# A change to a kernel

A Trainium2 kernel in raw Bass. Each change is traced through the code before it is run; then its result is given, and at the end why.

## The inputs

From the reference program:

~~~python
D_MODEL = 1024
BATCH = 1
SEQ = 512
DEPTH = 1
DEC_BATCH = 8
DEC_SEQ = 8
PAST_LEN = 2048
PAGE_SIZE = 128
D_MIX = D_MODEL
A_HEADS = 4
A_DK = 128
A_DV = 128
A_WIDTH = A_HEADS * A_DV
B_HEADS = 8
B_DH = 64
B_WIDTH = B_HEADS * B_DH
IDX_HEADS = 16
IDX_DIM = 64
TOPK_MAX = 256
ROPE_THETA = 500000.0
B_ROT = B_DH // 4
IDX_ROT = IDX_DIM // 4
HGRN_CHUNK = 64
Q_BLOCK = 128
LN_EPS = 1e-5
ALPHA = (2.0 * DEPTH) ** 0.25
BETA = (8.0 * DEPTH) ** -0.25
IN_WIDTHS = (A_HEADS * A_DK, A_HEADS * A_DK, A_WIDTH, A_WIDTH,
             B_WIDTH, B_WIDTH, B_WIDTH, B_WIDTH,
             IDX_HEADS * IDX_DIM, IDX_DIM, IDX_HEADS)
IN_OFFSETS = tuple(sum(IN_WIDTHS[: i + 1]) for i in range(len(IN_WIDTHS) - 1))
D_IN = sum(IN_WIDTHS)
kernel_name = "hymba_hgrn2_dsa_deepnorm_step"
_drawn_inputs = setup_inputs
def setup_inputs(seed: int = 0) -> dict:
    key = jax.random.key(seed)
    ks = jax.random.split(key, 16)
    n_pages = PAST_LEN // PAGE_SIZE
    n_used = DEC_BATCH * n_pages
    n_pool = (n_used * 5) // 4
    f32 = jnp.float32
    nrm = lambda k, shape, s: s * jax.random.normal(k, shape, f32)
    page_table = jax.random.permutation(ks[0], n_pool)[:n_used].reshape(DEC_BATCH, n_pages).astype(jnp.int32)
    return {
        "x_prompt": nrm(ks[1], (BATCH, SEQ, D_MODEL), 1.0),
        "x_sample": nrm(ks[2], (DEC_BATCH, DEC_SEQ, D_MODEL), 1.0),
        "cache_k": nrm(ks[3], (n_pool, DEPTH, PAGE_SIZE, B_HEADS, B_DH), 1.0),
        "cache_v": nrm(ks[4], (n_pool, DEPTH, PAGE_SIZE, B_HEADS, B_DH), 1.0),
        "cache_kidx": nrm(ks[5], (n_pool, DEPTH, PAGE_SIZE, IDX_DIM), 1.0),
        "state_hgrn": nrm(ks[6], (DEPTH, DEC_BATCH, A_HEADS, A_DK, A_DV), 0.5),
        "page_table": page_table,
        "w_in": nrm(ks[7], (DEPTH, D_MODEL, D_IN), D_MODEL ** -0.5),
        "hgrn_lb_logits": nrm(ks[8], (DEPTH + 1, A_HEADS * A_DK), 0.5),
        "hgrn_norm_g": 1.0 + nrm(ks[9], (DEPTH, A_DV), 0.02),
        "idx_norm_g": 1.0 + nrm(ks[10], (DEPTH, IDX_DIM), 0.02),
        "idx_norm_b": nrm(ks[11], (DEPTH, IDX_DIM), 0.02),
        "w_out": nrm(ks[12], (DEPTH, D_MIX, D_MODEL), BETA * D_MIX ** -0.5),
        "ln_g": 1.0 + nrm(ks[13], (DEPTH, D_MODEL), 0.02),
        "ln_b": nrm(ks[14], (DEPTH, D_MODEL), 0.02),
    }
def setup_inputs(seed=0):
    import zlib
    import numpy as np
    out = dict(_drawn_inputs(seed))
    spreads = {}
    factors = {'cache_k': 3.409,
     'cache_v': 2.709,
     'cache_kidx': 2.885,
     'hgrn_norm_g': 23.886,
     'idx_norm_b': 2.765,
     'ln_g': 7.447,
     'ln_b': 7.844}
    for name, (base, spread) in spreads.items():
        noise = np.random.default_rng([zlib.crc32(name.encode()), seed]).standard_normal(out[name].shape)
        drawn = base * np.exp(spread * noise) if base else spread * noise
        out[name] = __import__('jax').numpy.asarray(drawn.astype(out[name].dtype))
    for name, factor in factors.items():
        out[name] = (out[name] * factor).astype(out[name].dtype)
    return out
~~~

## The kernel

This version passes the check below. Parts that the changes do not touch are left out, as marked.

~~~python
from contextlib import ExitStack
import numpy as np
import concourse.bass as bass
from concourse import mybir
ALU = mybir.AluOpType
ACT = mybir.ActivationFunctionType
F32 = mybir.dt.float32
BF16 = mybir.dt.bfloat16
I32 = mybir.dt.int32
U8 = mybir.dt.uint8
AX = mybir.AxisListType
P = 128
D = 1024
SEQ = 512
NSEQ, NNEW = 8, 8
NS = NSEQ * NNEW
TOK = SEQ + NS
NT = SEQ // P
KC = D // P
HA = 4
HB, DH = 8, 64
HI = 16
PAGE, NPG = 128, 16
PAST = PAGE * NPG
W2 = HB * DH
LS = PAST + NS
TOPK_P, TOPK_S = min(256, SEQ // 4), min(256, (PAST + NNEW) // 4)
# ... lines 28 to 32 left out
TAKEN = -3.0e38
MASKED = -1.0e30
LEVELS = [0, 1, 2, 4, 8, 16, 32]
CH = 64
# ... lines 37 to 39 left out
def shape_constants():
# ... lines 41 to 53 left out
    tri = (k <= q)
# ... lines 55 to 57 left out
    own = (sq // NNEW == sk // NNEW) & (sk % NNEW <= sq % NNEW)
# ... lines 59 to 79 left out
class Tally:
    def __init__(self, eng, sem, n=0):
        self.eng, self.sem, self.n = eng, sem, n
    def add(self, ins):
        ins.then_inc(self.sem, 1)
        self.n = self.n + 1
    def wait(self):
        self.eng.wait_ge(self.sem, self.n)
    def link(self, ins):
        self.add(ins)
        self.wait()
def hybrid_step(nc, x_prompt, x_sample, cache_k, cache_v, cache_kidx, state_hgrn, page_table,
# ... lines 92 to 99 left out
    with ExitStack() as ctx:
        def sb(name, shape, dt=F32):
            return ctx.enter_context(nc.sbuf_tensor(name, shape, dt))
        def sem(name):
            return ctx.enter_context(nc.semaphore(name))
# ... lines 105 to 108 left out
        tri = sb("tri", [P, 3, P])
        own = sb("own", [NS, 3, NS])
# ... lines 111 to 126 left out
        bias_s = sb("bias_s", [NS, LS], BF16)
        small = sb("small", [P, 192])
        gn = sb("gn", [P, P])
        wbuf = sb("wbuf", [P, 2, KC, 512])
        ARENA = 25600
        arena = sb("arena", [P, ARENA])
        at = [0]
        def carve(n):
            a = at[0]
            at[0] += n
            assert at[0] <= ARENA, at[0]
            return arena[:, a:a + n]
        psum = ctx.enter_context(nc.psum_tensor("banks", [P, 8, 512], F32))
# ... lines 140 to 146 left out
        relu_p = carve(4 * 512).rearrange("p (b n) -> p b n", b=4)
        kiwi = carve((NT + 1) * 80).rearrange("p (t n) -> p t n", n=80)
# ... lines 149 to 154 left out
        LOADED = 13256
        assert at[0] <= LOADED, at[0]
        at[0] = LOADED
        relu_s = [carve(PAST) for _ in range(2)]
        kxT = [carve(PAST // 2) for _ in range(2)]
        qis = carve(NSEQ * P).rearrange("p (s h q) -> p s h q", s=NSEQ, h=HI)
        w_all = carve(NS)
# ... lines 162 to 169 stand in the diff
        table = relu_s[1][:, 0:NSEQ * NPG].bitcast(I32)
        table_f, picked = relu_s[1][:, 128:256], relu_s[1][:, 256:384]
        base16 = relu_s[1][:, 384:400]
        best = small[:, 96:128].rearrange("p (a n) -> p a n", a=4)
        xin = arena[:, ARENA - 5 * D:ARENA].rearrange("p (t n) -> p t n", n=D)
        assert at[0] <= ARENA
# ... lines 176 to 182 left out
        proj, proj_ev = sem("proj"), sem("proj_ev")
        var_ok, std_ok, kin_ok = sem("var_ok"), sem("std_ok"), sem("kin_ok")
        act_own, dve_own, pool_own = sem("act_own"), sem("dve_own"), sem("pool_own")
        roped = sem("roped")
# ... lines 187 to 191 left out
        bias_ok, sp_ok = sem("bias_ok"), sem("sp_ok")
        kidx_in, kidx_tr, kidx_ev = sems("kidx_in", NSEQ), sem("kidx_tr"), sem("kidx_ev")
        table_in, rows_ok, wk_in = sem("table_in"), sem("rows_ok"), sem("wk_in")
        kw, kw_out = sem("kw"), sem("kw_out")
        wseq_ok, rel, relu_ok, comb, rel_n, relun_ok, comb_n = (sem("wseq_ok"), sem("rel"), sem("relu_ok"), sem("comb"),
# ... lines 197 to 203 stand in the diff
        ROWS = [P] * NT + [NS]
        GROUPS = [(G_KI, 80), (G_QI, 512), (G_QI + 512, 512), (G_VB, 512), (G_KB, 512), (G_QB, 512), (G_GB, 512),
                  (G_IA, 512), (G_GA, 512)]
        WB = (0, 1, 0, 1, 0, 1, 0, 0, 0)
        WCOUNT = (0, 1, 1, 2, 2, 3, 3, 3 + KC, 3 + 2 * KC)
# ... lines 209 to 213 left out
        TB = 4
        CB = 6
# ... lines 216 to 218 left out
        EARLY = [(1, NT), (1, QT0), (2, NT), (1, QT0 + 1)]
        LATER = tiles(1, QT0 + 2, NT) + tiles(2, QT0, NT)
        ORDER = EARLY + LATER + tiles(3, 0, NT + 1) + tiles(4, 0, NT + 1) + [(5, NT)] + tiles(5, 0, NT)
        SLOT = {x: n for n, x in enumerate(ORDER)}
        FIRST_TILE = {g: [x for x in ORDER if x[0] == g][0] for g in range(1, GB_)}
        LAST_TILE = {g: [x for x in ORDER if x[0] == g][-1] for g in range(1, GB_)}
        ROPED_QI = 1 + 1 + NT - QT0
        ROPED_Q = {t: ROPED_QI + NT + 1 + (SLOT[5, t] - SLOT[5, NT]) + 1 for t in range(NT + 1)}
# ... lines 227 to 229 left out
        STORES = 3 * (NT + 1) * 16
# ... lines 231 to 243 left out
        w_f = [carve(KC * P).rearrange("p (c n) -> p c n", c=KC) for _ in range(2)]
        q32 = carve(2 * W2)
        assert at[0] <= SCORES
        at[0] = SCORES
        v_buf = [carve(4 * W2).rearrange("p (g n) -> p g n", n=W2) for _ in range(2)]
        masks = carve(W2).bitcast(BF16)
# ... lines 250 to 256 stand in the diff
        qbd = ga[:, NT]
        qdiag = [ga[:, 2 + a].rearrange("p (e b q) -> p e b q", e=16, b=4) for a in range(2)]
        q32_v = q32.rearrange("p (t e c) -> p t e c", t=2, e=16)
        seq = [small[:, a:a + 32] for a in (0, 160)]
# ... lines 261 to 267 left out
        k_in, v_in = sems("k_in", 2), sems("v_in", 2)
# ... lines 269 to 272 left out
        turned_new, diag_ok, qdiag_ok = sem("turned_new"), sem("diag_ok"), sem("qdiag_ok")
# ... lines 274 to 276 left out
        qbd_ok, banks_ok = sem("qbd_ok"), sem("banks_ok")
# ... lines 278 to 282 left out
        NG = 4 * NSEQ
# ... lines 284 to 300 left out
        def page_loads(e, cache, buf, arrived, n):
            for i in range(4):
                pg = e.value_load(pages[0:1, 4 * n + i:4 * n + i + 1], min_val=0, max_val=NPAGES - 1)
                e.dma_start(buf[n % 2][:, i, :],
                            cache[bass.ds(pg, 1), 0].rearrange("a p h d -> p (a h d)")).then_inc(arrived[n % 2], 16)
        def load_masks(e, a, groups):
            for b in groups:
# ... lines 308 to 316 stand in the diff
        assert at[0] <= LOADED
        at[0] = LOADED
# ... lines 319 to 358 left out
        KEY_BANKS = ((4, 5), (0, 1))
        OUT_BANKS = (2, 3, 6, 7)
# ... lines 361 to 420 left out
        with nc.Block() as block:
            @block.sync
            def _(sp):
# ... lines 424 to 430 left out
                for dst, src in ((sameq, c_sameq), (own, c_own), (pick_f, c_pick), (tri, c_tri)):
                    sp.dma_start(dst[:], src).then_inc(const_in, 16)
# ... lines 433 to 436 left out
                sp.wait_ge(pages_in, 32)
# ... lines 438 to 451 stand in the diff
                sp.wait_ge(qk, 5 * NSEQ)
                sp.dma_start(levels_f, c_levels.rearrange("p (l n) -> p l n", l=NLEV)).then_inc(lev_in, 16)
                sp.wait_ge(v_free, NG)
# ... lines 455 to 481 left out
                sp.wait_ge(state_st, 32)
# ... lines 483 to 496 stand in the diff
                    if FIRST_TILE[g] == (g, t):
                        pe.wait_ge(w_got[WB[g]], 16 * WCOUNT[g])
                    if n >= PB:
                        pe.wait_ge(proj_ev, n - PB + 1)
                    split = 2 if t == NT else 1
                    for c in range(KC):
                        for a in range(split):
                            mm = pe.matmul(psum[a * NS:a * NS + ROWS[t], n % PB, 0:w // split],
# ... lines 505 to 510 stand in the diff
            @block.tensor
            def _(pe):
# ... lines 513 to 602 left out
                pe.matmul(psum[0:NS, TB + 1, 0:NS], w_all, relu_n, start=True, stop=True).then_inc(comb_n, 1)
                def turn_queries(g, t):
                    if t == QT0:
                        pe.wait_ge(s_ok, 9)
                        pe.wait_ge(roped, ROPED_QI)
                    for job in query_jobs(t):
                        if job >= 2:
                            pe.wait_ge(qi_tr_ev, job - 1)
                        for c in range(4):
# ... lines 612 to 620 stand in the diff
                        r = DH * (h % 2)
                        pe.matmul(psum[:, TB + n % 4, 0:(b + 1) * P], qiT[r:r + DH, h // 2, b * P:(b + 1) * P],
                                  kiT[r:r + DH, 0:(b + 1) * P], start=True, stop=True).then_inc(prel, 1)
                def turn(x, bank):
                    n = TURN_NO[x]
                    src, t = (k_tok, q_tok)[x[0] == "q"], x[1]
                    pe.wait_ge(roped, ROPED_Q[t] if x[0] == "q" else ROPED_QI + t + 1)
# ... lines 628 to 633 left out
                def relevance_and_turns(g, t):
# ... lines 635 to 637 left out
                    prompt_relevance(g, t)
                    for x in turns[1:2]:
                        turn(x, RB)
# ... lines 641 to 647 stand in the diff
                    s, g = n // 4, n % 4
                    if n == 0:
                        pe.wait_ge(diag_ok, 1)
# ... lines 651 to 844 left out
                def turn_back(n, piece, r, width):
                    if n >= 2:
                        pe.wait_ge(turned_ev, n - 1)
                    for c in range(4):
                        src = piece(c)
# ... lines 850 to 1005 left out
            def queries_apart(copy, h, a):
# ... lines 1007 to 1024 stand in the diff
                        o = dest[0:ROWS[t], t, a * w // split:(a + 1) * w // split]
                        i_ = psum[a * NS:a * NS + ROWS[t], n % PB, 0:w // split]
                        if g == 5:
                            ins = nc.scalar.mul(o, i_, DH ** -0.5)
                        else:
                            ins = nc.scalar.copy(o, i_)
                        if split == 2 and a == 0:
                            ins.then_inc(act_own, 1)
                    if split == 2:
                        halves_out[0] += 1
                        act.wait_ge(act_own, halves_out[0])
                    ins.then_inc(proj_ev, 1)
                    if LAST_TILE[g] == (g, t) and g + 2 <= GB_:
                        load_w(act, g + 2)
                    if then:
                        then(g, t)
            @block.scalar
            def _(act):
# ... lines 1043 to 1050 left out
                for a in range(2):
                    act.wait_ge(kw, a + 1)
                    nc.scalar.copy(kiwi_f[:, a * HALF:(a + 1) * HALF], psum[0:80, a, 0:HALF]).then_inc(kw_out, 1)
                act.wait_ge(kw, 3)
                nc.scalar.copy(kiwi[:, 0:NT, :], psum[:, TB, 0:NT * 80].rearrange("p (t n) -> p t n", n=80)).then_inc(kw_out, 1)
                nc.scalar.copy(kiwi[0:NS, NT, :], psum[0:NS, TB, NT * 80:(NT + 1) * 80]).then_inc(kw_out, 1)
# ... lines 1057 to 1067 left out
                for s in range(NSEQ):
# ... lines 1069 to 1074 left out
                    if s == 5:
                        act.wait_ge(comb, 4)
                        for k in range(4):
                            scores_in_order(nc.scalar.copy, 0, k).then_inc(s_ok, 1)
                act.wait_ge(rel_n, 1)
                nc.scalar.activation(relu_n, psum[:, TB, 0:NS], ACT.Relu).then_inc(relun_ok, 1)
# ... lines 1081 to 1110 stand in the diff
                def turned_and_relu(g, t):
                    turns = TURN_AT[t] if g == 5 else []
                    for x in turns[0:1]:
                        turned_out(act, nc.scalar.copy, tr2_act, x, RB)
                    prompt_relu(g, t)
                    for x in turns[1:2]:
                        turned_out(act, nc.scalar.copy, tr2_act, x, RB)
                def load_wf(n):
                    act.dma_start(w_f[n % 2], w_rows[:, :, FEATURES[n] * P:(FEATURES[n] + 1) * P]).then_inc(wf_in[n % 2], 16)
                act_evac(act, LATER)
                act_evac(act, tiles(3, 0, NT + 1), queries_out)
# ... lines 1122 to 1128 stand in the diff
                    if x[0] in ("f", "g"):
                        kind, i, h = x
                        nc.scalar.copy((aF if kind == "f" else gF)[:, i, h * HALF:(h + 1) * HALF], psum[:, bank, 0:HALF]).then_inc(fill_ev, 1)
# ... lines 1132 to 1134 left out
                    if t < NT:
                        nc.scalar.copy(dest[:, t, :], psum[:, bank, :]).then_inc(fill_ev, 1)
# ... lines 1137 to 1147 left out
                def sample_queries():
                    act.wait_ge(q_zero, 1)
                    nc.scalar.copy(psum[:, OB, :], ga[:, 2]).then_inc(banks_ok, 1)
                    nc.scalar.copy(psum[:, MB, :], ga[:, 2]).then_inc(banks_ok, 1)
# ... lines 1152 to 1173 left out
                def probs_out(n):
# ... lines 1175 to 1179 left out
                    for i in range(4):
                        for b in range(4):
                            nc.scalar.copy(by_page[32 * b:32 * b + 32, i], turned_p[32 * i:32 * i + 32, b]).then_inc(p_ev, 1)
                def probs_new_out(s):
# ... lines 1184 to 1186 left out
                    nc.scalar.copy(pT_n, psum[:, MB, M_P]).then_inc(p_ev, 1)
                def exponential_new(s):
                    act.wait_ge(mx, 5 * s + 5)
                    if s:
                        act.wait_ge(p_tr, 5 * s)
                    nc.scalar.activation(probs_n[:, 0:NS], psum[:, MB, M_S], ACT.Exp, bias=nmx[s % 2][:, 4:5],
# ... lines 1193 to 1205 stand in the diff
                def fill_out(n):
                    kind, i, h = UNITS[n]
                    if kind == "f":
                        filled((kind, i, h))
                        m = FEATURES.index(i)
# ... lines 1211 to 1287 left out
                def squares(t):
# ... lines 1289 to 1291 left out
                    for h in range(HA):
                        w = slice(h * P, (h + 1) * P)
                        src = psum[:, OUT_BANKS[t], w] if t < NT else oa[0:NS, NT, w]
# ... lines 1295 to 1325 left out
            def _(dve):
                me = Tally(dve, dve_own)
                dve.wait_ge(table_in, 32)
                me.link(nc.vector.tensor_copy(table_f, table))
                me.link(nc.vector.tensor_tensor(picked.rearrange("p (s n) -> p s n", n=8),
                                                table_f.rearrange("p (s n) -> p s n", n=8),
                                                gather[:, 0:8].unsqueeze(1).to_broadcast([P, NSEQ * 2, 8]), ALU.mult))
                me.link(nc.vector.tensor_reduce(base16, picked.rearrange("p (s n) -> p s n", n=8), AX.X, ALU.add))
                nc.vector.tensor_scalar(rows[:], base16, gather[:, 8:9], None, ALU.add).then_inc(rows_ok, 1)
                dve.wait_ge(x_ev, 2 * (NT + 1))
# ... lines 1336 to 1341 stand in the diff
                me.wait()
# ... lines 1343 to 1349 left out
                nc.vector.tensor_scalar(w_rep.rearrange("p (h q) -> p h q", h=HI),
                                        kiwi[0:NS, NT, DH:DH + HI].unsqueeze(2).to_broadcast([NS, HI, NNEW]),
                                        (HI * DH) ** -0.5, None, ALU.mult).then_inc(wrep_ok, 1)
# ... lines 1353 to 1358 left out
                for a, op in ((0, ALU.mult), (1, ALU.add)):
                    ins = nc.vector.tensor_tensor(kin, kin, gki[:, a, :].unsqueeze(1).to_broadcast([P, NT + 1, DH]), op)
# ... lines 1361 to 1377 left out
                nc.vector.tensor_tensor(w_all, psum[:, CB, 0:NS], sameq[:], ALU.mult).then_inc(tr_ev, 1)
# ... lines 1379 to 1388 left out
                for s in range(NSEQ):
                    for b in range(2):
# ... lines 1391 to 1393 left out
                        nc.vector.tensor_copy(kxT[s % 2][:, b * 512:(b + 1) * 512],
                                              psum[:, TB + b, :]).then_inc(kidx_ev, 1)
# ... lines 1396 to 1420 stand in the diff
                        dve.wait_ge(qk, q_no(n - 2) + 1)
                    for a in range(2):
                        w = slice(1024 * a, 1024 * a + 1024)
                        nc.vector.transpose(kg[n % 2][:, w], k_buf[n % 2].rearrange("p g n -> p (g n)")[:, w]).then_inc(kg_ok, 1)
                def over_rows(op, mid, src):
                    nc_in = src.rearrange("p (i q) -> p q i", i=4).unsqueeze(1).to_broadcast([P, 4, NNEW, 4])
                    me.link(nc.vector.tensor_reduce(mid.rearrange("p (i q) -> p i q", i=4), nc_in, AX.X, op))
# ... lines 1428 to 1440 left out
                def negmax_new(s):
                    dve.wait_ge(qk, 5 * s + 5)
                    nc.vector.tensor_reduce(nmx[s % 2][:, 4:5], psum[:, MB, M_S], AX.X, ALU.max, negate=True).then_inc(mx, 1)
# ... lines 1444 to 1447 left out
                    nc.vector.tensor_reduce(nmax[s % 2], nmx[s % 2], AX.X, ALU.min).then_inc(nm_ok, 1)
# ... lines 1449 to 1461 left out
                def gather_out(s):
# ... lines 1463 to 1470 left out
                    nc.vector.scalar_tensor_tensor(osb[:, s, :], psum[:, MB, M_O], share[:, 4:5],
                                                   acc, ALU.mult, ALU.add).then_inc(o_ok, 1)
                def lower_bound():
                    dve.wait_ge(lb_ok, 2)
                    me.link(nc.vector.tensor_tensor(lbc, lbt[:, 0], lbt[:, 1], ALU.add))
                    me.link(nc.vector.reciprocal(lbc, lbc))
                    me.link(nc.vector.tensor_tensor(lb, lbt[:, 0], lbc, ALU.mult))
                    me.link(nc.vector.tensor_scalar(lbc, lb, -1.0, 1.0, ALU.mult, ALU.add))
# ... lines 1479 to 1485 stand in the diff
                        dve.wait_ge(sp_ok, 3)
                    dve.wait_ge(topk, base + max(k - 2, 0))
                    if step % 2 == 0:
                        nc.vector.max(best[:, b, :], SP[b]).then_inc(topk, 1)
# ... lines 1490 to 1510 stand in the diff
                        shares(s - 1)
# ... lines 1512 to 1521 left out
                def prompt_bias():
                    dve.wait_ge(topk, base + 3 * NG)
# ... lines 1524 to 1531 left out
                def forget_gate():
                    dve.wait_ge(sig_ok, 1)
                    for h in range(HA):
                        nc.vector.tensor_scalar(fg[:, h], fg[:, h], lbc[:, h:h + 1], lb[:, h:h + 1], ALU.mult, ALU.add).then_inc(f_ok, 1)
# ... lines 1536 to 1550 left out
                def longer_runs(l):
                    left, right = runs_of(l)
# ... lines 1553 to 1556 left out
                def decay_by(l, c):
                    left, right = chunk_runs(l, c)
# ... lines 1559 to 1566 left out
                def scores_out(n):
                    l, c = JOBS[n]
                    dve.wait_ge(lv, n + 1)
                    if c < NT:
                        out, mask, src = sc[:, c], levels[:, l], psum[:, 1 + n % 2, 0:HA * CH]
                    else:
                        out = sc_n.rearrange("p (h n) -> p h n", h=HA)
                        mask = levels[0:NS, l].rearrange("p (h n) -> p h n", h=HA)
                        src = psum[0:NS, 1 + n % 2, 0:HA * NS].rearrange("p (h n) -> p h n", h=HA)
# ... lines 1576 to 1624 left out
                def new_state(c):
# ... lines 1626 to 1628 left out
                    for h in range(HA):
                        old, st = (states[(c + a) % 2][:, h * P:(h + 1) * P] for a in (1, 0))
                        src = psum[:, KEY_BANKS[c // 2 % 2][c % 2], h * P:(h + 1) * P]
# ... lines 1632 to 1647 left out
                def norm_and_gate(t):
# ... lines 1649 to 1653 left out
                    for h in range(HA):
                        o = oa[0:r, t, h * P:(h + 1) * P]
                        src = psum[:, OUT_BANKS[t], h * P:(h + 1) * P] if t < NT else o
                        ins = nc.vector.scalar_tensor_tensor(o, src, v[:, h:h + 1], ga[0:r, t, h * P:(h + 1) * P],
                                                             ALU.mult, ALU.mult)
                    ins.then_inc(mixed, 1)
                def new_decode_state(h):
                    dve.wait_ge(skv, h + 1)
                    dve.wait_ge(sdec, h + 1)
                    for a in range(2):
                        v = s0[:, 4 * a:4 * a + 4, h, :]
                        ins = nc.vector.tensor_tensor(v, v, psum[:, 4 * (h % 2) + a, :].rearrange("p (s n) -> p s n", s=4),
                                                      ALU.add)
                    ins.then_inc(skv_ev, 1)
                def decode_gate(a):
                    dve.wait_ge(os_tr, a + 1)
                    for h in range(2):
                        g = mixB[DH * h:DH * h + DH, :, SEQ + 32 * a:SEQ + 32 * a + 32].rearrange(
                            "p j (s q) -> p j s q", q=NNEW)
                        src = psum[DH * h:DH * h + DH, (3, 7)[a], :].rearrange("p (s j x) -> p j s x", s=4, j=4)[
                            :, :, :, NNEW * h:NNEW * h + NNEW]
                        ins = nc.vector.tensor_tensor(g, src, g, ALU.mult)
# ... lines 1676 to 1723 left out
            def _(pool):
# ... lines 1725 to 1738 left out
                def rotate(view, r, t, heads):
# ... lines 1740 to 1751 left out
                    nc.gpsimd.tensor_tensor(x2, tmp[2], tmp[3], ALU.add).then_inc(roped, 1)
                def store(dst, src):
                    pool.dma_start(dst, src).then_inc(stored, 16)
# ... lines 1755 to 1759 left out
                for t in [NT] + list(range(QT0, NT)):
                    r = ROWS[t]
                    pool.wait_ge(proj_ev, SLOT[2, t] + 1)
                    pool.wait_ge(roped, n)
                    rotate(qi_tok[0:r, t, :].rearrange("p (h d) -> p h d", h=HI), r, t, HI)
                    n += 1
                for t in range(NT):
                    store(ki_prompt[0, t, 0], kin[:, t, :])
# ... lines 1768 to 1773 stand in the diff
                        if h == 0:
                            nc.gpsimd.tensor_copy(SP[b], src).then_inc(pacc, 1)
                        else:
                            pool.wait_ge(pacc, m)
                            nc.gpsimd.tensor_tensor(SP[b], SP[b], src, ALU.add).then_inc(pacc, 1)
                        if h == HI - 1:
                            d = SP[b][:, b * P:]
                            pool.wait_ge(pacc, m + 1)
                            me.link(nc.gpsimd.tensor_tensor(d, d, tri[:, 0, :], ALU.mult))
                            nc.gpsimd.tensor_tensor(d, d, tri[:, 1, :], ALU.add).then_inc(sp_ok, 1)
                pool.wait_ge(const_in, NCONST)
                pool.wait_ge(roped, n)
# ... lines 1786 to 1793 left out
                nc.gpsimd.memset(low, 0.0).then_inc(diag_ok, 1)
                for g, view in ((3, v_tok), (4, k_tok), (5, q_tok)):
                    for t in [x[1] for x in ORDER if x[0] == g]:
                        r = ROWS[t]
                        pool.wait_ge(proj_ev, SLOT[g, t] + 1)
                        if g in (4, 5):
                            pool.wait_ge(roped, n)
# ... lines 1801 to 1806 stand in the diff
                        for t in range(NT):
                            store(out_p[0, t, 0].rearrange("p h d -> p (h d)"), view[:, t, :])
                        store(out_s[:, 0].rearrange("s t h d -> (s t) (h d)"), view[0:NS, NT, :])
# ... lines 1810 to 1823 stand in the diff
                        pool.wait_ge(turned_new, 1)
                    page_loads(pool, cache_v, v_buf, v_in, m)
                pool.wait_ge(v_free, NG)
# ... lines 1827 to 1830 left out
                for h in range(HA):
                    if h == 2:
                        pool.wait_ge(lmax, NA)
                    nc.gpsimd.tensor_tensor(qx[h], seqcols.rearrange("p (s n) -> p s n", s=NSEQ),
                                            qE[:, h, SEQ:TOK].unsqueeze(1).to_broadcast([P, NSEQ, NS]),
                                            ALU.mult).then_inc(qx_ok, 1)
                pool.wait_ge(gn_in, 16)
                pool.wait_ge(gate_ok, 2)
                for t in range(NT + 1):
                    r = ROWS[t]
                    v = ga[0:r, t].rearrange("p (h n) -> p h n", h=HA)
                    nc.gpsimd.tensor_tensor(v, v, gn[0:r].unsqueeze(1).to_broadcast([r, HA, P]), ALU.mult).then_inc(gate_ok, 1)
                def values_apart(h):
                    nc.gpsimd.tensor_tensor(vx[h], ia[0:NS, NT, h * P:(h + 1) * P].unsqueeze(1).to_broadcast([NS, NSEQ, P]),
                                            ofseq[:].unsqueeze(2).to_broadcast([NS, NSEQ, P]), ALU.mult).then_inc(vx_ok, 1)
# ... lines 1846 to 1873 left out
    for i, shape in enumerate(_OUTS):
# ... lines 1875 to 1878 left out
~~~

## The check

Each version is built for the chip and then run in the instruction-level simulator with its race detector on. The run must end, and the outputs must be finite and agree with the reference within bounds. A version can fail by a data race, a semaphore race, a deadlock, NaN or inf, wrong values, a read of memory that it has not written, or a refusal by the build. The simulator fills memory that was never written with NaN and refuses most reads of bytes that still belong to an earlier tile. The race detector takes semaphore waits and drains, with what follows from them, as order. Queue order serves between TensorE's matmuls and transposes, except in the row-tile case below; on another engine it does not order a compute instruction's write after an earlier compute instruction's read, whatever the distance. It also counts as data races, when nothing orders them, two engines on one PSUM bank and 32-partition quadrant, reads included; two matmuls from different row tiles of one tiling mode into one bank and quadrant; and two Pool instructions in which different Q7 cores both read or both write the same 16 partitions, the cores being counted from each operand's start partition. A wait on an engine's compute instruction covers its earlier compute instructions. Most reads of SBUF or PSUM bytes last written under another tensor's name are refused, padding included.

## Change 1, to the kernel above

~~~diff
--- before.py
+++ after.py
@@ -162,8 +162,14 @@
         w_seq = carve(NSEQ * 32).rearrange("p (s n) -> p s n", s=NSEQ)
         relu_n = carve(NS)
         SCORES = at[0]
-        S = carve(LS)[0:NS]
-        newbias = carve(NS)[0:NS]
+        assert SCORES == LOADED + 3 * PAST + NSEQ * P + 2 * NS + NSEQ * 32
+        HL = PAST // 2
+        S = carve(HL + NS)
+        left = carve(HL + NS)
+        lists = arena[:, LOADED + 3 * PAST:LOADED + 3 * PAST + HL + NS]
+        best_of, other, after, upper = (lists[:, a * TOPK_S:(a + 1) * TOPK_S] for a in range(4))
+        newbias = relu_n[0:NS]
+        least, short_by = small[:, 153:154], small[:, 154:155]
         SP = {b: bias_p[:, POFF[b]:POFF[b] + (b + 1) * P] for b in (1, 2, 3)}
         kiwi_f = relu_s[0][0:80, 0:TOK]
         w_k = relu_s[0][:, 640:1280].rearrange("p (c n) -> p c n", c=KC)
@@ -197,7 +203,7 @@
                                                                 sem("rel_n"), sem("relun_ok"), sem("comb_n"))
         ofseq_in = sem("ofseq_in")
         prel, prelu, pacc, weighed = sem("prel"), sem("prelu"), sem("pacc"), sem("weighed")
-        s_ok, topk = sem("s_ok"), sem("topk")
+        s_ok, topk, dacc = sem("s_ok"), sem("topk"), sem("dacc")
         stored = sem("stored")
         NSTORE = [0]
         halves_out = [0]
@@ -250,7 +256,7 @@
         mark, marks_t, low = (carve(32) for _ in range(3))
         row_sums = [carve(32) for _ in range(2)]
         qst = arena[:, 23040:23040 + 2 * W2]
-        assert qst.shape == q32.shape and SCORES + LS + NS <= 23040
+        assert qst.shape == q32.shape and SCORES + 2 * (HL + NS) <= 23040
         pick4 = runs[:, 0:256].bitcast(BF16)
         tops = [runs[:, 256 + a * P:256 + (a + 1) * P].rearrange("p (g n) -> p g n", g=4) for a in range(2)]
         sums_t = runs[:, 512:544]
@@ -308,9 +314,6 @@
                 e.dma_start(masks[32 * b:32 * b + 32, a * W2:(a + 1) * W2].rearrange("p (g n) -> p g n", g=4),
                             bias_s[32 * a:32 * a + 32, 0:PAST].rearrange("p (g b n) -> p b g n", g=4, b=4)[:, b]
                             ).then_inc(masks_got[a], 16)
-        def hold(dve, value):
-            dve.wait_ge(topk, value)
-            nc.vector.memset(small[:, 95:96], 0.0)
         at[0] = KEEP2
         xr = [carve(D) for _ in range(2)]
         shares_of = [carve(P) for _ in range(2)]
@@ -438,14 +441,14 @@
                 sp.wait_ge(comb, NSEQ)
                 page_loads(sp, cache_k, k_buf, k_in, 0)
                 page_loads(sp, cache_k, k_buf, k_in, 1)
+                sp.wait_ge(bias_ok, 1)
+                load_masks(sp, 0, range(4))
+                load_masks(sp, 1, range(4))
                 sp.wait_ge(roped, ROPED_Q[NT])
                 for t in range(2):
                     for a in range(4):
                         sp.dma_start(qst[32 * a:32 * a + 32, t * W2:(t + 1) * W2],
                                      q_tok[32 * t:32 * t + 32, NT, :]).then_inc(new_in, 16)
-                sp.wait_ge(bias_ok, 1)
-                load_masks(sp, 0, range(2))
-                load_masks(sp, 1, range(4))
                 for n in range(2, NG):
                     sp.wait_ge(kg_ok, 2 * (n - 1))
                     page_loads(sp, cache_k, k_buf, k_in, n)
@@ -483,14 +486,18 @@
                 sp.wait_ge(y_st[0], 48)
                 sp.wait_ge(y_st[1], 32)
                 sp.wait_ge(stored, NSTORE[0])
-            def indexer_jobs(g, t):
-                n = 5 * (SLOT[g, t] - SLOT[4, 0])
-                return range(n, min(n + 5, 3 * HI)) if n >= 0 else range(0)
+            HOSTS = [(4, t, 1) for t in range(NT + 1)] + [(5, NT, 1)] + [(5, t, a) for t in range(NT - 1) for a in range(2)]
+            assert 4 * len(HOSTS) == 3 * HI
+            def indexer_jobs(g, t, at_end=1):
+                if (g, t, at_end) not in HOSTS:
+                    return range(0)
+                n = 4 * HOSTS.index((g, t, at_end))
+                return range(n, n + 4)
             def late_tiles():
                 return tiles(4, 0, NT + 1) + [(5, NT)] + tiles(5, 0, NT)
             def query_jobs(t):
                 return (2 * (t - QT0), 2 * (t - QT0) + 1) if QT0 <= t < NT else ()
-            def pe_project(pe, order, then=None):
+            def pe_project(pe, order, then=None, middle=None):
                 for g, t in order:
                     n = SLOT[g, t]
                     w = GROUPS[g][1]
@@ -505,6 +512,8 @@
                                            xT[:, c, t * P:t * P + ROWS[t]],
                                            wbuf[:, WB[g], c, a * w // split:(a + 1) * w // split],
                                            start=(c == 0), stop=(c == KC - 1), skip_group_check=(split == 2))
+                        if middle and c == KC // 2 - 1:
+                            middle(g, t)
                     mm.then_inc(proj, 1)
                     if then:
                         then(g, t)
@@ -612,9 +621,9 @@
                             c0 = (4 * (job % 2) + c) * P
                             mm = pe.transpose(psum[:, TB + job % 2, c * P:(c + 1) * P], qi_tok[:, t, c0:c0 + P], ident[:])
                         mm.then_inc(qi_tr, 1)
-                def prompt_relevance(g, t):
+                def prompt_relevance(g, t, at_end=1):
                     pe.wait_ge(qi_tr_ev, 2 * (NT - QT0))
-                    for n in indexer_jobs(g, t):
+                    for n in indexer_jobs(g, t, at_end):
                         b, h = n // HI + 1, n % HI
                         if n >= 4:
                             pe.wait_ge(prelu, n - 3)
@@ -641,7 +650,7 @@
                 pe.wait_ge(relu_ok, 4 * NSEQ)
                 pe_project(pe, LATER)
                 pe_project(pe, tiles(3, 0, NT + 1), turn_queries)
-                pe_project(pe, late_tiles(), relevance_and_turns)
+                pe_project(pe, late_tiles(), relevance_and_turns, lambda g, t: prompt_relevance(g, t, 0))
                 def queries(s, j):
                     return qbd[:, s * NS + 16 * j:s * NS + 16 * j + 16]
                 def logits(n):
@@ -1007,18 +1016,21 @@
                 return copy(qis[DH * a:DH * a + DH, :, 8 * h:8 * h + 8, :].rearrange("p s h q -> p h s q"),
                             psum[0:DH, CB + h, :].rearrange("p (h s q) -> p h s q", h=8, s=NSEQ))
             def scores_in_order(copy, a, k):
-                to = S[32 * a:32 * a + 32, 0:PAST].rearrange("p (b n e h) -> p b h e n", b=2, e=4, h=2)
-                return copy(to[:, k // 2, k % 2], psum[32 * k:32 * k + 32, CB + a, :].rearrange("p (e n) -> p e n", e=4))
+                r = NS * (k // 2) + 32 * a
+                to = S[r:r + 32, 0:HL].rearrange("p (n e h) -> p h e n", e=4, h=2)
+                return copy(to[:, k % 2], psum[32 * k:32 * k + 32, CB + a, :].rearrange("p (e n) -> p e n", e=4))
             def turned_out(e, copy, done, x, bank):
                 dst, t = (kT, qT)[x[0] == "q"], x[1]
                 e.wait_ge(tr2, TURN_NO[x] + 1)
                 copy(dst[:, :, t * P:t * P + ROWS[t]],
                      psum[:, bank, :].rearrange("p (c n) -> p c n", c=4)[:, :, 0:ROWS[t]]).then_inc(done, 1)
-            def act_evac(act, order, then=None):
+            def act_evac(act, order, then=None, middle=None):
                 for g, t in order:
                     dest = (None, qi_tok[:, :, 0:512], qi_tok[:, :, 512:1024], v_tok, k_tok, q_tok)[g]
                     w = GROUPS[g][1]
                     n = SLOT[g, t]
+                    if middle:
+                        middle(g, t)
                     act.wait_ge(proj, n + 1)
                     split = 2 if t == NT else 1
                     for a in range(split):
@@ -1081,30 +1093,30 @@
                 act.wait_ge(comb, NSEQ)
                 for k in range(2):
                     scores_in_order(nc.scalar.copy, 1, k).then_inc(s_ok, 1)
-                act.wait_ge(comb_n, 1)
-                nc.scalar.copy(S[:, PAST:], psum[0:NS, TB + 1, 0:NS]).then_inc(s_ok, 1)
                 def queries_out(g, t):
                     for job in query_jobs(t):
                         h = job % 2
                         act.wait_ge(qi_tr, job + 1)
                         nc.scalar.copy(qiT[:, 4 * h:4 * h + 4, t * P:(t + 1) * P],
                                        psum[:, TB + h, :].rearrange("p (c n) -> p c n", c=4)).then_inc(qi_tr_ev, 1)
-                def prompt_relu(g, t):
+                def prompt_relu(g, t, at_end=1):
                     def weigh(n):
                         b, h = n // HI + 1, n % HI
                         act.wait_ge(prelu, n + 1)
                         nc.scalar.mul(relu_p[:, n % 4, 0:(b + 1) * P], relu_p[:, n % 4, 0:(b + 1) * P],
                                       kiwi[:, b, DH + h:DH + h + 1]).then_inc(weighed, 1)
-                    jobs = indexer_jobs(g, t)
+                    jobs = indexer_jobs(g, t, at_end)
                     for n in jobs:
                         w = (n // HI + 2) * P
                         act.wait_ge(prel, n + 1)
-                        if n >= 4:
+                        if n >= HI + 4:
+                            act.wait_ge(dacc, n - 3 - HI)
+                        elif n >= 4:
                             act.wait_ge(pacc, n - 3)
                         nc.scalar.activation(relu_p[:, n % 4, 0:w], psum[:, TB + n % 4, 0:w], ACT.Relu).then_inc(prelu, 1)
-                        if n > jobs[0]:
+                        if n > jobs[0] and n < HI:
                             weigh(n - 1)
-                    if jobs:
+                    if jobs and jobs[-1] < HI:
                         weigh(jobs[-1])
                 act.wait_ge(lb_ok, 1)
                 nc.scalar.activation(lbt, lbt, ACT.Exp).then_inc(lb_ok, 1)
@@ -1122,7 +1134,7 @@
                 act.wait_ge(comb, NSEQ)
                 load_wf(0)
                 load_wf(1)
-                act_evac(act, late_tiles(), turned_and_relu)
+                act_evac(act, late_tiles(), turned_and_relu, lambda g, t: prompt_relu(g, t, 0))
                 def filled(x, bank=FB):
                     n = FILL_NO[x]
                     act.wait_ge(fill, n + 1)
@@ -1193,13 +1205,11 @@
                                          accum_out=sums[s % 2][:, 4:5]).then_inc(ex, 1)
                     act.wait_ge(nm_ok, s + 1)
                     nc.scalar.activation(cexp[s % 2], nmx[s % 2], ACT.Exp, bias=nmax[s % 2], scale=-1.0).then_inc(c_ok, 1)
-                act.wait_ge(pacc, 3 * HI)
+                act.wait_ge(pacc, HI)
+                act.wait_ge(dacc, 2 * HI)
                 act.wait_ge(stored, STORES)
                 act.wait_ge(tr2, len(TURNS))
                 sample_queries()
-                act.wait_ge(banks_ok, 2)
-                act.wait_ge(bias_ok, 1)
-                load_masks(act, 0, range(2, 4))
                 act.wait_ge(turned_new, 1)
                 queries_apart_by_group(0)
                 queries_apart_by_group(1)
@@ -1336,6 +1346,7 @@
                 me.add(nc.vector.memset(mv[:], 1.0))
                 me.add(nc.vector.memset(kiwi[NS:P, NT, :], 0.0))
                 me.add(nc.vector.memset(w_seq, 0.0))
+                me.add(nc.vector.memset(S[0:NS, HL:], TAKEN))
                 dve.wait_ge(kw_out, 4)
                 for t in range(NT + 1):
                     me.add(nc.vector.bn_stats(stats[0:ROWS[t], t, :], kiwi[0:ROWS[t], t, 0:DH]))
@@ -1396,25 +1407,67 @@
                 dve.wait_ge(comb, NSEQ)
                 for k in (2, 3):
                     scores_in_order(nc.vector.tensor_copy, 1, k).then_inc(s_ok, 1)
+                dve.wait_ge(comb_n, 1)
+                nc.vector.tensor_tensor(newbias, psum[0:NS, TB + 1, 0:NS], own[:, 0, :], ALU.mult).then_inc(s_ok, 1)
                 dve.wait_ge(s_ok, 9)
-                me.link(nc.vector.tensor_tensor(S[:, PAST:], S[:, PAST:], own[:, 0, :], ALU.mult))
-                nc.vector.tensor_tensor(S[:, PAST:], S[:, PAST:], own[:, 1, :], ALU.add).then_inc(topk, 1)
+                nc.vector.tensor_tensor(S[NS:P, HL:], newbias, own[:, 1, :], ALU.add).then_inc(topk, 1)
                 dve.wait_ge(lb_in, 2 * HA * 16)
                 me.link(nc.vector.tensor_tensor(lb, lbl[:, 0], lbl[:, 1], ALU.max))
                 nc.vector.tensor_tensor(lbt, lbl, lb.unsqueeze(1).to_broadcast([P, 2, HA]), ALU.subtract).then_inc(lb_ok, 1)
-                with dve.Fori(0, TOPK_S // 8) as r:
-                    hold(dve, r * 2 + 1)
-                    nc.vector.max(best[0:NS, 0, :], S).then_inc(topk, 1)
-                    hold(dve, r * 2 + 2)
-                    nc.vector.match_replace(S, best[0:NS, 0, :], S, TAKEN).then_inc(topk, 1)
-                dve.wait_ge(topk, 2 * (TOPK_S // 8) + 1)
-                for g in range(4):
-                    c = slice(g * 512, (g + 1) * 512)
-                    me.add(nc.vector.tensor_scalar(bias_s[:, c].rearrange("p (b i n) -> p i b n", b=4, i=4),
-                                                   S[:, c].rearrange("p (i b n) -> p i b n", b=4, i=4),
-                                                   0.9 * TAKEN, MASKED, ALU.is_gt, ALU.mult))
-                me.link(nc.vector.tensor_scalar(newbias, S[:, PAST:], 0.9 * TAKEN, MASKED, ALU.is_gt, ALU.mult))
-                nc.vector.tensor_tensor(bias_s[:, PAST:], newbias, own[:, 2, :], ALU.add).then_inc(bias_ok, 1)
+                def best_of_halves():
+                    for r in range(TOPK_S // 8):
+                        eight = best_of[:, 8 * r:8 * r + 8]
+                        scores = left if r else S
+                        dve.wait_ge(topk, 2 * r + 1)
+                        nc.vector.max(eight, scores).then_inc(topk, 1)
+                        if r + 1 < TOPK_S // 8:
+                            dve.wait_ge(topk, 2 * r + 2)
+                            nc.vector.match_replace(left, eight, scores, TAKEN).then_inc(topk, 1)
+                    dve.wait_ge(topk, 2 * (TOPK_S // 8))
+                def last_taken():
+                    lo, hi = slice(0, NS), slice(NS, P)
+                    me.add(nc.vector.tensor_copy(other[lo], best_of[hi, ::-1]))
+                    me.link(nc.vector.tensor_copy(other[hi], best_of[lo, ::-1]))
+                    me.add(nc.vector.tensor_tensor(after[lo], best_of[lo], other[lo], ALU.is_lt))
+                    me.link(nc.vector.tensor_tensor(after[hi], best_of[hi], other[hi], ALU.is_le))
+                    me.link(nc.vector.tensor_scalar(upper, after, -TAKEN, 0.5 * TAKEN, ALU.mult, ALU.add))
+                    me.link(nc.vector.tensor_tensor(upper, upper, best_of, ALU.max))
+                    me.link(nc.vector.tensor_reduce(least, upper, AX.X, ALU.min))
+                    me.link(nc.vector.scalar_tensor_tensor(upper, best_of, least, after, ALU.is_gt, ALU.add))
+                    me.link(nc.vector.tensor_reduce(short_by, upper, AX.X, ALU.add))
+                    me.link(nc.vector.tensor_scalar(short_by, short_by, -1.0, float(TOPK_S), ALU.mult, ALU.add))
+                def sample_bias():
+                    equal, upto = left, lists
+                    me.link(nc.vector.tensor_scalar(equal, S, least, None, ALU.is_equal))
+                    me.link(nc.vector.tensor_tensor_scan(upto, equal, equal, 0.0, ALU.add, ALU.max))
+                    me.link(nc.vector.scalar_tensor_tensor(equal, upto, short_by, equal, ALU.is_gt, ALU.mult))
+                    me.link(nc.vector.scalar_tensor_tensor(S, S, least, equal, ALU.is_lt, ALU.add))
+                    for g in range(4):
+                        of_half = S[NS * (g // 2):NS * (g // 2) + NS, (g % 2) * 512:(g % 2) * 512 + 512]
+                        me.add(nc.vector.tensor_scalar(bias_s[:, g * 512:(g + 1) * 512].rearrange("p (b i n) -> p i b n", b=4, i=4),
+                                                       of_half.rearrange("p (i b n) -> p i b n", b=4, i=4),
+                                                       MASKED, None, ALU.mult))
+                    me.link(nc.vector.tensor_scalar(newbias, S[NS:P, HL:], MASKED, None, ALU.mult))
+                    nc.vector.tensor_tensor(bias_s[:, PAST:], newbias, own[:, 2, :], ALU.add).then_inc(bias_ok, 1)
+                def weigh(n):
+                    b, h = n // HI + 1, n % HI
+                    src, w = relu_p[:, n % 4, 0:(b + 1) * P], kiwi[:, b, DH + h:DH + h + 1]
+                    dve.wait_ge(prelu, n + 1)
+                    if h == 0:
+                        nc.vector.tensor_scalar(SP[b], src, w, None, ALU.mult).then_inc(dacc, 1)
+                    else:
+                        dve.wait_ge(dacc, n - HI)
+                        nc.vector.scalar_tensor_tensor(SP[b], src, w, SP[b], ALU.mult, ALU.add).then_inc(dacc, 1)
+                    if h == HI - 1:
+                        d = SP[b][:, b * P:]
+                        dve.wait_ge(dacc, n - HI + 1)
+                        me.link(nc.vector.tensor_tensor(d, d, tri[:, 0, :], ALU.mult))
+                        nc.vector.tensor_tensor(d, d, tri[:, 1, :], ALU.add).then_inc(sp_ok, 1)
+                best_of_halves()
+                last_taken()
+                sample_bias()
+                for n in range(HI, 3 * HI):
+                    weigh(n)
                 def turn_keys(n):
                     dve.wait_ge(k_in[n % 2], 64 * (n // 2) + 64)
                     if n >= 2:
@@ -1479,7 +1532,7 @@
                 def new_queries():
                     dve.wait_ge(new_in, 8 * 16)
                     nc.vector.transpose(q32, qst).then_inc(turned_new, 1)
-                base = 2 * (TOPK_S // 8) + 1
+                base = 2 * (TOPK_S // 8)
                 def strike(k):
                     b, step = k % 3 + 1, k // 3
                     if k == 0:
@@ -1490,21 +1543,22 @@
                     else:
                         nc.vector.match_replace(SP[b], best[:, b, :], SP[b], TAKEN).then_inc(topk, 1)
                 new_queries()
-                dve.wait_ge(diag_ok, 1)
-                dve.wait_ge(pacc, 3 * HI)
-                dve.wait_ge(roped, ROPED_Q[NT - 1])
-                dve.wait_ge(stored, STORES)
+                dve.wait_ge(proj, len(ORDER))
                 for n in range(NG + 1):
                     s, g = n // 4, n % 4
                     more = n < NG
                     if n == 0:
                         turn_keys(0)
                         turn_keys(1)
+                        dve.wait_ge(diag_ok, 1)
                     elif 1 < n < NG:
                         turn_keys(n)
                     if 0 < n < NG:
                         strike(3 * n)
                         strike(3 * n + 1)
+                    if n == 4:
+                        dve.wait_ge(pacc, HI)
+                        dve.wait_ge(stored, STORES)
                     if g == 1 and s > 0:
                         gather_out(s - 1)
                     if g == 0 and s:
@@ -1768,6 +1822,8 @@
                 store(ki_sample[:, 0].rearrange("s t d -> (s t) d"), kin[0:NS, NT, :])
                 def weigh(g, t):
                     for m in indexer_jobs(g, t):
+                        if m >= HI:
+                            return
                         b, h = m // HI + 1, m % HI
                         src = relu_p[:, m % 4, 0:(b + 1) * P]
                         pool.wait_ge(weighed, m + 1)
@@ -1801,6 +1857,9 @@
                             rotate(view[0:r, t, :].rearrange("p (h d) -> p h d", h=HB), r, t, HB)
                             n += 1
                         weigh(g, t)
+                        if (g, t) == (5, 1):
+                            pool.wait_ge(bias_ok, 1)
+                            page_loads(pool, cache_v, v_buf, v_in, 0)
                     out_p, out_s = {3: (v_prompt, v_sample), 4: (k_prompt, k_sample)}.get(g, (None, None))
                     if out_p is not None:
                         pool.wait_ge(roped, n)
@@ -1810,14 +1869,13 @@
                 assert NSTORE[0] == STORES
                 pool.wait_ge(ofseq_in, 16)
                 pool.wait_ge(gn_in, 16)
-                pool.wait_ge(pacc, 3 * HI)
+                pool.wait_ge(dacc, 2 * HI)
                 for v in (ga[:, 2], probs_n, qbd):
                     me.add(nc.gpsimd.memset(v, 0.0))
                 me.add(nc.gpsimd.memset(eps, EPS))
                 me.wait()
                 nc.gpsimd.memset(ga[:, 3], 0.0).then_inc(q_zero, 1)
-                pool.wait_ge(bias_ok, 1)
-                for m in range(NG):
+                for m in range(1, NG):
                     if m >= 2:
                         pool.wait_ge(v_free, m - 1)
                     if m == 1:
~~~

### Trace

1. Diff in order.
   - Arena: `S` becomes [128, HL+NS] with halves on partitions 0-63 and 64-127. New `left` and `lists` (with `best_of`, `other`, `after`, `upper`), `newbias` over `relu_n`, `least`/`short_by` at small 153/154.
   - Semaphore `dacc`; qst assert; `hold` removed.
   - SP: all mask loads, now before qst.
   - HOSTS: 12 places of 4 jobs, some in mid-projection (PE and ACT `middle`).
   - `scores_in_order` remapped; the ninth `s_ok` moves from ACT to DVE.
   - ACT: weighs only n<16, waits `dacc` from n=20; loses waits `banks_ok` 2 and `bias_ok` 1 and its mask loads.
   - DVE: memset of the pad, unrolled top-k, merge, scan, weighing of jobs 16-47; `base` 64; four waits before the page loop replaced.
   - Pool: weighs m<16, loads value page 0 after tile (5,1), waits `dacc` 32.

2. Space. relu_s takes 13256 to 17352, kxT to 19400, qis to 20424, w_all to 20488, w_seq to 20744, relu_n to 20808. The assert gives 13256+6144+1024+128+256 = 20808. `S` ends at 21896 and `left` at 22984; qst starts at 23040. `lists` is 19400..20488, over qis and w_all. Their last PE reader is the `comb_n` matmul, and DVE waits `comb_n` 1 before the first `max`. Whether `w_f`, which ACT loads after `comb`, ends by 19400 depends on left-out lines 231-243; four page buffers' worth from LOADED (2·2048+2·1024) would end exactly there.

3. Is the pad memset safe over xin (20480..25600)? It stands after `dve.wait_ge(x_ev, 2 * (NT + 1))`, beside the w_seq memset in the same region. It is a `me.add`, and later `me` waits cover it before `max`.

4. `s_ok`: four copies at a=0, two ACT, two DVE, one `newbias`: 9. PE's `turn_queries` waits 9 before reusing bank 5, so DVE's read of `psum[0:NS, TB + 1]` is ordered. `newbias` overwrites relu_n after `comb_n`. Inputs at partition 0 with output `S[NS:P, HL:]` at 64 have equal input quadrants, so no quadrant hang arises.

5. Top-k counts. Start is topk=1. Round 0 waits 1, max gives 2, waits 2, replace gives 3. Round 15 waits 31. Round 31 waits 63 and max gives 64, with no replace. `base` = 64; strike k waits 64+k-2, which is the completion of strike k-3. This closes.

6. Does the merge select the same set? The lists descend, so `L[i]` meets `U[255-i]`; `is_lt` below and `is_le` above make exactly one of each pair lose. Kept entries form a prefix of each half. `upper` is +1.5e38 for losers, -1.5e38 for kept before the max, so `least` is the smallest kept value per row. `short_by` = 256-(#greater)-(#losers) = equals to keep. A half with none kept gets least 1.5e38 and short_by 0. The scan (equal+state) max equal is a running count. `S` becomes 1 for excluded, 0 for kept, times -1e30: for the past columns, the old bias. Values hold. The `::-1` slice is a negative free-dimension step; the Trainium skill's VectorE page admits step -1, and whether the builder's slicing takes it is not shown.

7. Overwrites: `upto` covers `best_of`, whose last reads are linked. `equal` is `left`, read last by max 31, waited at topk 64. Bias copies are `me.add`, and the following `me.link` covers them, so `bias_ok` means `S` and `left` are free. Value page 0 (20808..22856) waits `bias_ok`. Page 1 (22856..24904) waits `turned_new`. Whether Pool has waited `pages_in` by then lies in left-out lines.

8. Jobs. 12·4 = 48. PE job n waits prelu n-3. ACT n=4..19 waits pacc n-3 (at most 16). n=20 waits dacc 1, which is job 16; n=47 waits dacc 28, job 43. DVE n=17 waits dacc 1, n=33 waits 17. ACT weighing: jobs 12-15 weigh 12, 13, 14, then 15; job 16 weighs none. Pool takes m 0..15 on (4,0)..(4,3).
   Cycle? ACT's middle for (5,0) waits on relevance that PE issues after four contraction steps; PE needs proj_ev of tile n-PB, `qi_tr_ev` and earlier `prelu` counts, already given. DVE reaches weighing without waiting on these jobs. Pool's `bias_ok` wait at (5,1) needs only DVE. No cycle.
   The mid-projection matmuls go to banks 4-7, and proj banks are n % PB. PB is not printed, but the end-of-tile jobs already use TB+n%4 beside proj banks still in use.

9. `sp_ok`: one increment by Pool, two by DVE, wait 3 is the total. DVE's in-place steps on SP[2], SP[3] wait their own `dacc`.

10. Removed block on ACT: `act.wait_ge(banks_ok, 2)`, `act.wait_ge(bias_ok, 1)`, masks. SP takes over the masks with `bias_ok`. What did `banks_ok` 2 protect? `sample_queries` runs `nc.scalar.copy(psum[:, OB, :], ga[:, 2]).then_inc(banks_ok, 1)` and the same for MB: two ACT reads of ga[:, 2]. Next, `queries_apart_by_group(0)` by its name and the alias `qdiag = [ga[:, 2 + a]...]` fills the diagonal blocks of ga[:, 2] on ACT. That is a write after reads on one engine, which queue order does not cover. The remaining wait is `turned_new` 1, raised by DVE's transpose of qst, which depends on new_in and not on these copies. So `turned_new` can be long satisfied. `q_zero` and `dacc` 32 precede the reads. The bodies at lines 1152-1173 are left out; a wait there on a later ACT instruction would cover the copies, but none is printed.

11. DVE's replaced waits. `proj` 30-odd (len(ORDER)) covers PE's reads of xT and wbuf for kg; `diag_ok` follows; `stored` and `pacc` come at n=4, before `gather_out` at n=5. `roped` is dropped; the place of kg and of the rotation temporaries is left out, so this stays unsettled. Pool's `dacc` 32 implies prelu 48 and, through ACT's job 19, pacc 16.

12. Weighing. Arithmetic, counts and progress close. The exposed place is step 10: the printed lines drop the only visible order between ACT's reads of ga[:, 2] and its next writes there. If no hidden wait stands between them, the race detector would report it on every schedule. The early kg writes come second. The forecast is a data race on ga[:, 2], with a pass possible through an unseen wait.

Verdict before the run: it fails with a data race (chance of passing: 46 in 100).

### Result

The version failed with a data race.

~~~text
RaceCondition: Single-core race (core 0)
WRITE(arena) without proper synchronization with prior op READ(arena) which is Activation instruction #180, but this WRITE is only synchronized with Activation instructions through #173.
Prior Instruction I-5915 : ACT TensorCopy out=[dt.float32@banks_set+3584:[[4096, 128], [1, 512]]] in=[dt.float32@arena_set+7168:[[25600, 128], [1, 512]]]  update:S[banks_ok]++1
Current Instruction I-5920 : ACT TensorCopy wait:S[turned_new]>=1 out=[dt.float32@arena_set+7168:[[25600, 32], [32, 16], [1, 8]]] in=[dt.float32@arena_set+19400:[[25600, 32], [32, 16], [1, 8]]]  update:S[qdiag_ok]++1
~~~

## Trying a fix

Step 10 found it. The prior read, Activation #180, is `sample_queries` copying `ga[:, 2]` (arena+7168) to banks+3584; the write raising `qdiag_ok` waits only `turned_new`, with order through #173. The removed `act.wait_ge(banks_ok, 2)` supplied the missing order, so that line must return.

~~~diff
--- before.py
+++ after.py
@@ -1211,4 +1211,5 @@
                 act.wait_ge(tr2, len(TURNS))
                 sample_queries()
+                act.wait_ge(banks_ok, 2)
                 act.wait_ge(turned_new, 1)
                 queries_apart_by_group(0)
~~~

Both copies out of `ga[:, 2]` raise `banks_ok`, so a wait for 2 covers both reads before the diagonal blocks are written. The copies stand earlier on the same engine, so no deadlock is added and no space is used. `bias_ok` already precedes `turned_new` through DVE order, and the mask loads stay on SP. The remaining risk is a race hidden behind this one, chiefly the earlier `kg` writes without the `roped` wait, whose placement is not printed. Chance of passing: 77 in 100.

The patched version passed the check.

The pass confirms that both reads of `ga[:, 2]` now end before its next writes; the patched version was not run on a chip. The patch cures the fault with exactly the missing order and gives up no part of the change. "So that line must return" is too strong: any wait that covers both copies and stands before the first write to `ga[:, 2]` would also serve.

## Why change 1 failed

The check decides the case: on an engine other than TensorE, queue order does not order a compute instruction's write after an earlier compute instruction's read, whatever the distance. Before the change, `act.wait_ge(banks_ok, 2)` supplied that order. Whether a later ScalarE write can overtake an earlier ScalarE read on a chip is left open here.

On a chip. Not run on a chip.

The trace in hindsight. Step 10 decided it: it listed the waits that left with the removed block and asked what each had guarded. Two numbers are false. Step 2 calls 2·2048+2·1024 "four page buffers' worth", but that sum is 6144, which is three buffers of 2048; its end at 19400 is right. Step 11 has "`proj` 30-odd (len(ORDER))"; with `QT0` equal to 1, as `SP` suggests, `ORDER` likely holds 4+4+5+5+1+4 = 23 tiles, and `QT0` equal to 0 would give 25.

Steps 2, 7, 8, 10 and 11 leaned on left-out lines. The message settles step 10's doubt about a hidden wait. Its input address 19400 likely places `q32` there, so `w_f`, carved just before, would end there, as step 2 supposed. The passing run settles the `::-1` slice of step 6, and since the patched version keeps step 11's replaced waits, the early `kg` writes pass this check.

To carry over. When a block on an engine's queue is moved or removed, check what each wait deleted with it guarded for the later instructions on that queue. On an engine other than TensorE this includes a write after an earlier read on the same queue.
